# A change to a kernel

A Trainium2 kernel in raw Bass. Each change is traced through the code before it is run; then its result is given, and at the end why.

## The inputs

From the reference program:

~~~python
D_MODEL = 1024
BATCH = 1
SEQ = 256
DEPTH = 1
CHUNK = 64
Q_BLOCK = 128
HEAD_DIM = 64
N_HEADS_A = 8
N_HEADS_B = 8
N_IDX_HEADS = 8
IDX_DIM = 64
MAX_SELECTED_KEYS = 256
ROT_DIM = HEAD_DIM // 4
ROPE_THETA = 500000.0
N_EXPERTS = 32
TOP_K = 4
D_EXPERT = D_MODEL
SWIGLU_LIMIT = 7.0
SWIGLU_ALPHA = 1.702
EXPERT_BLOCK = 256
RMS_EPS = 1e-6
PROJ_WIDTHS = (N_HEADS_A * HEAD_DIM, HEAD_DIM, HEAD_DIM, N_IDX_HEADS * IDX_DIM, IDX_DIM, N_IDX_HEADS, N_HEADS_B * HEAD_DIM, N_HEADS_B * HEAD_DIM, N_HEADS_B * HEAD_DIM, D_MODEL, D_MODEL)
D_PROJ = sum(PROJ_WIDTHS)
kernel_name = 'hybrid_dsa_stickbreak_moe_block'
_drawn_inputs = setup_inputs
def setup_inputs(seed: int = 0) -> dict:
    key = jax.random.key(seed)
    ks = jax.random.split(key, 16)
    def normal(k, shape, scale):
        return jax.random.normal(k, shape, jnp.float32) * scale
    L = DEPTH
    wa = N_HEADS_A * HEAD_DIM
    wb = N_HEADS_B * HEAD_DIM
    return {
        'x': normal(ks[0], (BATCH, SEQ, D_MODEL), 1.0),
        'norm_mix_g': 1.0 + normal(ks[1], (L, D_MODEL), 0.02),
        'w_in': normal(ks[2], (L, D_MODEL, D_PROJ), D_MODEL ** -0.5),
        'q_norm_g': 1.0 + normal(ks[3], (L, HEAD_DIM), 0.02),
        'k_norm_g': 1.0 + normal(ks[4], (L, HEAD_DIM), 0.02),
        'w_proj_a': normal(ks[5], (L, wa, D_MODEL), wa ** -0.5),
        'w_proj_b': normal(ks[6], (L, wb, D_MODEL), wb ** -0.5),
        'w_out': normal(ks[7], (L, D_MODEL, D_MODEL), D_MODEL ** -0.5),
        'norm_ffn_g': 1.0 + normal(ks[8], (L, D_MODEL), 0.02),
        'w_router': normal(ks[9], (L, D_MODEL, N_EXPERTS), D_MODEL ** -0.5),
        'b_router': normal(ks[10], (L, N_EXPERTS), 0.01),
        'w_gate_up': normal(ks[11], (L, N_EXPERTS, D_MODEL, 2 * D_EXPERT), D_MODEL ** -0.5),
        'b_gate_up': normal(ks[12], (L, N_EXPERTS, 2 * D_EXPERT), 0.01),
        'w_down': normal(ks[13], (L, N_EXPERTS, D_EXPERT, D_MODEL), D_EXPERT ** -0.5),
        'b_down': normal(ks[14], (L, N_EXPERTS, D_MODEL), 0.01),
    }
def setup_inputs(seed=0):
    import zlib
    import numpy as np
    out = dict(_drawn_inputs(seed))
    spreads = {}
    factors = {'q_norm_g': 7.078, 'k_norm_g': 5.212, 'b_gate_up': 8.0, 'b_down': 8.0}
    for name, (base, spread) in spreads.items():
        noise = np.random.default_rng([zlib.crc32(name.encode()), seed]).standard_normal(out[name].shape)
        drawn = base * np.exp(spread * noise) if base else spread * noise
        out[name] = jnp.asarray(drawn.astype(out[name].dtype))
    for name, factor in factors.items():
        out[name] = (out[name] * factor).astype(out[name].dtype)
    return out
~~~

## The kernel

This version passes the check below. Parts that the changes do not touch are left out, as marked.

~~~python
from contextlib import ExitStack
import numpy as np
import concourse.bass as bass
from concourse import mybir
F32 = mybir.dt.float32
BF16 = mybir.dt.bfloat16
I32 = mybir.dt.int32
U32 = mybir.dt.uint32
ALU = mybir.AluOpType
ACT = mybir.ActivationFunctionType
AX_X = mybir.AxisListType.X
P = 128
D = 1024
KC = D // P
SEQ = 256
TB = SEQ // P
HD = 64
# ... lines 18 to 27 left out
GU, DN = 4, 2
# ... lines 29 to 40 left out
HSCALE = HD ** -0.5
QA, KA, VA, QI, KI, WI = 0, 512, 576, 640, 1152, 1216
QB, KB, VB, GA, GB = 1224, 1736, 2248, 2760, 3784
NTM = 1224
C_ID, C_SLOT, C_ADM, C_CAUSAL, C_OFF, C_EYE = 0, 128, 256, 768, 1152, 1156
# ... lines 46 to 49 left out
def shape_constants():
# ... lines 51 to 53 left out
    c[:, C_ID:C_ID + P] = p == q
# ... lines 55 to 77 left out
def hybrid_block(nc, x, norm_mix_g, w_in, q_norm_g, k_norm_g, w_proj_a, w_proj_b, w_out,
                 norm_ffn_g, w_router, b_router, w_gate_up, b_gate_up, w_down, b_down, consts, out):
    with ExitStack() as ctx:
        def sb(name, shape, dt=F32):
            return ctx.enter_context(nc.sbuf_tensor(name, shape, dt))
        def sem(name):
            return ctx.enter_context(nc.semaphore(name))
# ... lines 85 to 88 left out
        X = sb("X", [P, TB, D])
        norm_pair = sb("norm_pair", [P, 4096])
        XR = norm_pair[:, 0:2048].rearrange("p (b n) -> p b n", b=TB)
        XT = norm_pair[:, 2048:4096].rearrange("p (k t) -> p k t", k=KC)
# ... lines 93 to 98 left out
        G = gflat.rearrange("p (c r t) -> p c r t", c=KC, r=2)
# ... lines 100 to 102 left out
        wide_router = once[:, 832:832 + KC * NE + P - NE]
        tab = once[:, 1184:1312].bitcast(BF16).rearrange("p (a q) -> p a q", a=2)
        qg = once[:, 1312:1440].rearrange("p (a d) -> p a d", a=2)
        gst = once[0:2 * KC, 1440:1568]
        br = once[:, 1568:1600]
        mhalf = once[:, 1600:1618]
        SC = att[:, 0:512].rearrange("p (b t) -> p b t", b=TB)
        MB = att[:, 512:1024].rearrange("p (b t) -> p b t", b=TB)
        OAT = att[:, 1024:2048].rearrange("p (j t) -> p j t", j=NP2)
# ... lines 112 to 123 stand in the diff
        KBT = slot(6, 1024, 1024).rearrange("p (j t) -> p j t", j=NP2)
        QIT = slot(7, 0, 1024).rearrange("p (j t) -> p j t", j=NP2)
        KIT = slot(7, 1024, 256)
        SPt = slot(7, 1280, 768).rearrange("p (r c) -> p r c", r=2)
        W1 = slot(8)
        W2 = slot(9)
        TM = ring[:, 2048 * 10:2048 * 10 + TB * NTM].rearrange("p (b n) -> p b n", b=TB)
        NT = ring[:, 23040:23808].rearrange("p (r c) -> p r c", r=2)
        ET = ring[:, 23808:24576].rearrange("p (r c) -> p r c", r=2)
# ... lines 133 to 157 left out
        before, every = tab[:, 0, :], tab[:, 1, :]
# ... lines 159 to 161 left out
        ident = cst[:, C_ID:C_ID + P]
# ... lines 163 to 170 left out
        sinp = cst_once[:, C_SIN - C_KEPT:][:, 0:TB * RH].rearrange("p (b r) -> p b r", b=TB)
        off = cst[:, C_OFF:C_OFF + 4]
        eye3 = cst[0:3 * NE, C_EYE:C_EYE + NE]
        Pp = ctx.enter_context(nc.psum_tensor("Pp", [P, 2, 512], F32))
        Ap = ctx.enter_context(nc.psum_tensor("Ap", [P, 4, 512], F32))
        Bp = ctx.enter_context(nc.psum_tensor("Bp", [P, 2, 512], F32))
        Gps, Ups, Yps, Tps = Pp[:, 0, :], Pp[:, 1, :], Bp[:, 0, :], Bp[:, 1, :]
        Rps = Bp[:, 0, 0:3 * NE].rearrange("p (z e) -> p z e", z=3)
        in_c, in_id, in_v, in_b, in_r = (sem(n) for n in ("in_c", "in_id", "in_v", "in_b", "in_r"))
# ... lines 180 to 186 stand in the diff
        v_chain = sem("v_chain")
        a_chain = sem("a_chain")
        g_chain = sem("g_chain")
        bias_ok, a_bsp, v_bsp = sem("bias_ok"), sem("a_bsp"), sem("v_bsp")
        in_g, p_half, m_gn, a_gn = sem("in_g"), sem("p_half"), sem("m_gn"), sem("a_gn")
        a_sq, v_ms, p_rt, v_xr = sem("a_sq"), sem("v_ms"), sem("p_rt"), sem("v_xr")
        g_tab, g_wr, v_hs = sem("g_tab"), sem("g_wr"), sem("v_hs")
        m_xt, a_xt, v_xt = sem("m_xt"), sem("a_xt"), sem("v_xt")
        m_half, a_half = sem("m_half"), sem("a_half")
        v_roti, v_rota = sem("v_roti"), sem("v_rota")
        m_ti, v_ti, m_ta, v_ta = sem("m_ti"), sem("v_ti"), sem("m_ta"), sem("v_ta")
        m_sc, a_relu, v_sum = sem("m_sc"), sem("a_relu"), sem("v_sum")
        m_lg, v_lg, a_ex, v_pr = sem("m_lg"), sem("v_lg"), sem("a_ex"), sem("v_pr")
        m_pt, v_pt, m_pv, v_pv = sem("m_pt"), sem("v_pt"), sem("m_pv"), sem("v_pv")
        m_bz, a_bl, v_bs = sem("m_bz"), sem("a_bl"), sem("v_bs")
        m_bc, v_ba, a_bp, m_bv, a_bo = sem("m_bc"), sem("v_ba"), sem("a_bp"), sem("m_bv"), sem("a_bo")
        a_sig, m_mg, v_mg, m_wo = sem("a_sig"), sem("m_mg"), sem("v_mg"), sem("m_wo")
        m_lr, v_tk, a_ge, v_as, m_rk, v_rk = (sem(n) for n in ("m_lr", "v_tk", "a_ge", "v_as", "m_rk", "v_rk"))
        m_g, a_g, v_gp = sem("m_g"), sem("a_g"), sem("v_gp")
        last_half = sem("last_half")
        m_g0, d_x0, gu_first = sem("m_g0"), sem("d_x0"), sem("gu_first")
        d_oh, m_ga, d_xt, m_gu = sem("d_oh"), sem("m_ga"), sem("d_xt"), sem("m_gu")
        a_xg, m_tx = sem("a_xg"), sem("m_tx")
        d_gm, a_sg, d_act, m_ht, d_ht = sem("d_gm"), sem("a_sg"), sem("d_act"), sem("m_ht"), sem("d_ht")
        d_loc, d_pg = sem("d_loc"), sem("d_pg")
        m_gt, a_gt, m_y, a_y = sem("m_gt"), sem("a_gt"), sem("m_y"), sem("a_y")
        o_full, o_pe, o_dve, o_act, o_loc = (sem(n) for n in ("o_full", "o_pe", "o_dve", "o_act", "o_loc"))
        m_end, v_out, a_out, outs = sem("m_end"), sem("v_out"), sem("a_out"), sem("outs")
# ... lines 215 to 218 left out
        def uview(u, n=512):
            flat = slot(2, 0, 4096) if u == 2 else unit[:, u % 2, :]
            return flat[:, 0:8 * n].rearrange("p (k n) -> p k n", k=8)
# ... lines 222 to 224 left out
        units = [[(uview(0), cols(QI, 512))],
                 [(uview(1, 200)[:, :, 0:72], cols(KI, 72)), (uview(1, 200)[:, :, 72:200], cols(KA, 128))],
                 [(uview(2), cols(QA, 512))], [(uview(3), cols(QB, 512))], [(uview(4), cols(KB, 512))],
                 [(uview(5), cols(VB, 512))], [(uview(6), cols(GA, 512))], [(uview(7), cols(GA + 512, 512))],
                 [(uview(8), cols(GB, 512))], [(uview(9), cols(GB + 512, 512))],
# ... lines 230 to 237 left out
        places = [more[:, :, :].rearrange("p a n -> p (a n)"), two_slots(4), two_slots(5), two_slots(3),
                  att_pair[:, 0:4096], unit[:, 1, :], two_slots(0), unit[:, 0, :], two_slots(1), two_slots(2),
                  norm_pair[:, :], gate_rest[:, 2048:6144]]
# ... lines 241 to 248 left out
            return sum(by_rows(i) for i in range(e + 1))
        def features(t, k):
            return t[:, (k // 4) * 512:(k // 4 + 1) * 512].rearrange("p (m j h) -> p m h j", m=2, h=2)[:, (k % 4) // 2, k % 2, :]
        def first_tokens(r):
            return (Tps[:, 0:256], Yps[:, 256:512])[r].rearrange("p (c s) -> p c s", c=4)
        def full_count(turn):
            halves = (turn % PLACES in HALVED) + (turn % PLACES == 0 and turn >= PLACES)
            return 16 * (turn // PLACES + 1 + halves)
        def at_slots(k):
            return ((k % 4) * 2 + k // 4) * SLOTS
# ... lines 259 to 271 stand in the diff
            def load(turn, full=None):
                e, i = use[turn]
                src = gu_src(e, i) if i < GU else dn_src(e, i - GU)
                sp.dma_start(places[turn % PLACES], src).then_inc(full or place_full[turn % PLACES], 16)
            for u in range(11):
                if u >= 3:
                    sp.wait_ge(m_half, 4 if u == 3 else 2 if u == 4 else 2 * (u - 1))
                if u:
                    load_unit(u)
                else:
                    load_first_unit()
# ... lines 283 to 289 stand in the diff
                    sp.dma_start(WR[:, :, :], w_router[0].rearrange("(k p) n -> p k n", p=P)).then_inc(in_r, 16)
                if u >= 5 and u < 8:
                    load_unit(u + 6)
                if u == 4:
                    sp.dma_start(gpair[:, :].rearrange("p (s h) -> p s h", h=2),
                                 norm_ffn_g[0].rearrange("(s p h) -> p s h", p=P, h=2)).then_inc(in_gp, 16)
                if u == 9:
                    load(0)
            def released(turn):
# ... lines 299 to 301 left out
                elif i == GU - 1:
                    sp.wait_ge(m_gu, e0 + 1)
                elif i < TURNS - 1:
# ... lines 305 to 307 left out
            def load_half(turn, h, full=None):
                e, i = use[turn]
                src = gu_src(e, i) if i < GU else dn_src(e, i - GU)
                part = slice(2048 * h, 2048 * h + 2048)
                sp.dma_start(places[turn % PLACES][:, part], src[:, part])\
# ... lines 313 to 317 left out
            sp.wait_ge(m_mg, KC)
# ... lines 319 to 357 left out
                released(turn)
                load(turn)
            released(LAST)
            load_half(LAST, 0, last_half)
            load_half(LAST, 1)
            for b in range(TB):
                sp.wait_ge(v_out, b + 1)
                sp.dma_start(out[0, b * P:(b + 1) * P, 0:512], X[:, b, 0:512]).then_inc(outs, 16)
            sp.wait_ge(outs, 64)
# ... lines 367 to 372 stand in the diff
            nc.gpsimd.memset(ONEB[:, :], 1.0).then_inc(bias_ok, 1)
            nc.gpsimd.memset(wide_router[:, KC * NE:], 0.0)
            def inverse_root(n, count, c):
                pool.wait_ge(v_ms, count)
                nc.gpsimd.tensor_tensor(sm[:, 40 + c:40 + c + n], sm[:, 20 + c:20 + c + n], mhalf[:, 0:n], ALU.pow)\
                    .then_inc(p_rt, 1)
            pool.wait_ge(p_half, 1)
            inverse_root(1, 1, 0)
            inverse_root(1, 2, 1)
# ... lines 382 to 386 left out
            nc.gpsimd.tensor_tensor(WR[:, :, :], WR[:, :, :], g_neg.unsqueeze(2).to_broadcast([P, KC, NE]), ALU.mult)\
                .then_inc(g_wr, 1)
            pool.wait_ge(in_gp, 16)
            nc.gpsimd.tensor_tensor(gpair[:, :], gpair[:, :], mhalf[:, 0:KC], ALU.mult).then_inc(g_pr, 1)
# ... lines 391 to 393 left out
        def _(pe):
            mm, tr = nc.tensor.matmul, nc.tensor.transpose
            nhalf = [0]
            def half_bank():
                h = nhalf[0]
                if h >= 2:
                    pe.wait_ge(a_half, h - 1)
                return Pp[:, h % 2, :]
            def close_half(ins):
                ins.then_inc(m_half, 1)
                nhalf[0] += 1
            def token_half(u, b, n):
                if b == 0:
# ... lines 407 to 412 stand in the diff
            def column_half(u, hf):
                if hf == 0:
                    pe.wait_ge(unit_in[u], 16)
                bank = half_bank()
                for t in range(2):
                    for k in range(KC):
                        c = (2 * hf + t) * P
                        last = mm(bank[:, t * SEQ:(t + 1) * SEQ], uview(u)[:, k, c:c + P], XT[:, k, :],
                                  start=k == 0, stop=k == KC - 1)
                close_half(last)
            pe.wait_ge(in_id, 16)
# ... lines 424 to 449 stand in the diff
            def query_key_transposes(q0, kbank):
                for b in range(TB):
                    for j in range(NP2):
                        tr(Ap[:, q0 + j // 2, (j % 2) * SEQ + b * P:(j % 2) * SEQ + (b + 1) * P],
                           TM[:, b, (QI if q0 == 0 else QA) + j * P:][:, 0:P], ident)
                    last = tr(kbank[:, b * P:(b + 1) * P], KD[:, b, 0:P] if q0 == 0 else KD[:, b, P:2 * P], ident)
                return last
            pe.wait_ge(v_roti, 1)
            query_key_transposes(0, Ap[:, 2, :]).then_inc(m_ti, 1)
            def head_products(qT, kT, b, base, nk):
                for j in range(NP2):
                    for r in range(2):
                        h = slice(64 * r, 64 * r + 64)
                        if nk == SEQ:
                            dst = Ap[:, 2 * r + j // 2, (j % 2) * SEQ:(j % 2 + 1) * SEQ]
                        else:
                            dst = Ap[:, base + r, j * P:(j + 1) * P]
                        last = mm(dst, qT[h, j, b * P:(b + 1) * P], kT[h, 0:nk], start=True, stop=True)
                return last
            def b_logits(p):
                if p >= 1:
                    pe.wait_ge(a_bo, p)
                for r in range(2):
                    h = slice(64 * r, 64 * r + 64)
                    mm(Bp[:, r, 0:SEQ], KBT[h, p, 0:P], QBT[h, p, :], start=True, stop=False, skip_group_check=True)
                for r in range(2):
                    h = slice(64 * r, 64 * r + 64)
                    last = mm(Bp[:, r, SEQ:384], KBT[h, p, P:SEQ], QBT[h, p, P:SEQ], start=False, stop=False,
                              skip_group_check=True)
                last.then_inc(m_bz, 1)
            def b_sums(p):
                pe.wait_ge(v_bs, p + 1)
                for r in range(2):
                    mm(Bp[:, r, 0:384], lneg, SPt[:, r, :], start=False, stop=False, skip_group_check=True)
                    last = mm(Bp[:, r, P:SEQ], oneg, SPt[:, r, SEQ:384], start=False, stop=True,
                              skip_group_check=True)
                last.then_inc(m_bc, 1)
            def b_values(p):
                pe.wait_ge(a_bp, p + 1)
                for r in range(2):
                    c = slice((2 * p + r) * HD, (2 * p + r + 1) * HD)
                    mm(Bp[64 * r:64 * r + 64, 0, 0:SEQ], VBt[:, 0, c], ET[:, r, 0:SEQ], start=True, stop=False,
                       skip_group_check=True)
                for r in range(2):
                    c = slice((2 * p + r) * HD, (2 * p + r + 1) * HD)
                    last = mm(Bp[64 * r:64 * r + 64, 0, P:SEQ], VBt[:, 1, c], ET[:, r, SEQ:384], start=False,
                              stop=True, skip_group_check=True)
                last.then_inc(m_bv, 1)
            def turn_probabilities(b, count):
# ... lines 499 to 502 left out
                for r in range(2):
                    for kb in range(b + 1):
                        for j in range(NP2):
                            c = (r * NP2 + j) * nk + kb * P
                            last = tr(Ap[:, r * (b + 1) + kb, j * P:(j + 1) * P], W1[:, c:c + P], ident)
                last.then_inc(m_pt, 1)
            def a_values(b, bank, count):
                pe.wait_ge(v_pt, count)
                for kb in range(b + 1):
                    for r in range(2):
                        c = (r * (b + 1) + kb) * 512
                        last = mm(Ap[64 * r:64 * r + 64, bank, :], TM[:, kb, VA:VA + HD], W2[:, c:c + 512],
                                  start=kb == 0, stop=kb == b, skip_group_check=True)
# ... lines 516 to 524 left out
            query_key_transposes(2, Bp[:, 0, :]).then_inc(m_ta, 1)
# ... lines 526 to 560 left out
            for c in range(KC):
                if c >= 2:
                    pe.wait_ge(v_mg, c - 1)
                else:
                    pe.wait_ge(a_half, nhalf[0] - 1 + c)
                for ab, (u, o) in enumerate(((10, OAT), (11, OBT))):
                    pe.wait_ge(unit_in[u], 16)
                    for j in range(NP2):
                        last = mm(Pp[:, c % 2, ab * SEQ:(ab + 1) * SEQ], urows(u)[:, j, c * P:(c + 1) * P],
                                  o[:, j, :], start=j == 0, stop=j == NP2 - 1)
                last.then_inc(m_mg, 1)
            def out_projection(b, hf, c0=0, c1=KC):
                for c in range(c0, c1):
# ... lines 574 to 577 left out
                    last = mm(Ap[:, 2 * b + hf, :], XT[:, c, b * P:(b + 1) * P],
                              urows(12 + c // 4)[:, c % 4, hf * 512:(hf + 1) * 512], start=c == 0, stop=c == KC - 1)
                if c1 == KC:
                    last.then_inc(m_wo, 1)
            def turn_h(b, i):
                pe.wait_ge(v_hs, 2 * b + i + 1)
                bank = Bp[:, i, :] if b == 0 else Ap[:, i, :]
                for k in range(4 * i, 4 * i + 4):
                    last = tr(bank[:, (k % 4) * P:(k % 4 + 1) * P], X[:, b, k * P:(k + 1) * P], ident)
                last.then_inc(m_xt, 1)
            def router_products(b, i):
                pe.wait_ge(a_xt, 9 + 2 * b + i)
                for k in range(4 * i, 4 * i + 4):
                    last = mm(Pp[:, 0, b * P:(b + 1) * P], XT[:, k, b * P:(b + 1) * P],
                              wide_router[:, k * NE:k * NE + P],
                              start=k == 0, stop=k == KC - 1, skip_group_check=True)
# ... lines 594 to 605 left out
            out_projection(1, 1, 4, KC)
            pe.wait_ge(g_tab, 1)
            pe.wait_ge(v_as, 1)
            mm(Rps[:, 0, :], before, AS[:, 0, :], start=True, stop=True, skip_group_check=True).then_inc(m_rk, 1)
            router_products(1, 0)
            turn_h(1, 1)
            def gather_first(b, r):
                for k in range(4 * r, 4 * r + 4):
                    last = mm(first_tokens(r)[:, k % 4, :], features(X[:, b, :], k), OH[:, b, :],
                              start=b == 0 and k == 0, stop=b == 1, skip_group_check=True)
                return last
            def biases():
                for q in range(4):
                    mm((Gps, Ups)[q // 2][64 * (q % 2):64 * (q % 2) + 64, :], SELE[:, :],
                       bias3[:, q * 512:(q + 1) * 512], start=True, stop=False, skip_group_check=True)
# ... lines 621 to 628 left out
            mm(Rps[:, 2, :], every, AS[:, 1, :], start=False, stop=True, skip_group_check=True).then_inc(m_rk, 1)
# ... lines 630 to 666 left out
            def down(w, s, bank=Yps, turned=hT, c0=0, c1=4):
                for c in range(c0, c1):
                    for hf in range(2):
                        last = mm(bank[64 * hf:64 * hf + 64, :], turned[:, c, s, :],
                                  w[:, c * 1024 + hf * 512:][:, 0:512], start=s == 0 and c == 0,
                                  stop=s == DN - 1 and c == 3, skip_group_check=True)
                return last
            def turn_gates():
                tr(Gps[:, 0:P], PG[:, 0, :], ident)
                return tr(Gps[:, P:SEQ], PG[:, 1, :], ident)
            def scatter(b, start=False, stop=False, gates=GT):
                for hf in range(2):
                    h = slice(64 * hf, 64 * hf + 64)
                    last = mm(Ap[:, 2 * b + hf, :], gates[h, b * P:(b + 1) * P], ysb[h, :],
                              start=start, stop=stop, skip_group_check=True)
# ... lines 682 to 691 left out
            def add_h():
                for b in range(TB):
                    for hf in range(2):
                        mm(Ap[:, 2 * b + hf, :], ident, X[:, b, hf * 512:(hf + 1) * 512], start=False, stop=False,
                           skip_group_check=True)
# ... lines 697 to 701 left out
            def overflow():
                with pe.Fori(0, NE) as e:
                    with pe.Fori(0, OB) as j:
# ... lines 705 to 710 left out
                        for k in range(KC):
# ... lines 712 to 725 left out
            def gate_up_expert(e):
# ... lines 727 to 732 left out
                for k in range(KC):
# ... lines 734 to 740 left out
                    if k == KC - 1:
                        last.then_inc(m_gu, 1)
                    elif k % 2:
                        last.then_inc(gu_used, 1)
            def expert(e):
# ... lines 746 to 755 left out
                elif e != BREAK:
# ... lines 757 to 812 left out
        def _(dve):
            V = nc.vector
            chain = [0]
            def link(ins):
                chain[0] += 1
                ins.then_inc(v_chain, 1)
                dve.wait_ge(v_chain, chain[0])
            def rsqrt(ss, n, width, count):
                v, y, t = (sm[:, i:i + n] for i in (20, 40, 60))
                V.tensor_scalar(v, ss, 1.0 / width, EPS, ALU.mult, ALU.add).then_inc(v_ms, 1)
                dve.wait_ge(p_rt, count)
                link(V.tensor_tensor(t, y, y, ALU.mult))
                link(V.tensor_tensor(t, t, v, ALU.mult))
                link(V.tensor_scalar(t, t, -0.5, 1.5, ALU.mult, ALU.add))
                link(V.tensor_tensor(y, y, t, ALU.mult))
                return y
            def rotate(view, nheads):
                tmp = RT.rearrange("p a t -> p (a t)")[:, 0:2 * TB * nheads * ROT].rearrange(
                    "p (z b h r) -> p z b h r", z=2, b=TB, h=nheads)
                for b in range(TB):
# ... lines 833 to 836 left out
                    V.tensor_tensor(tmp[:, 1, b, :, 0:RH], view[:, b, :, RH:ROT], nb, ALU.mult)
                    link(V.tensor_tensor(tmp[:, 1, b, :, RH:ROT], view[:, b, :, 0:RH], pb, ALU.mult))
                for b in range(TB):
                    last = V.tensor_tensor(view[:, b, :, 0:ROT], tmp[:, 0, b], tmp[:, 1, b], ALU.add)
                return last
            def root_correction(b, count):
                v, y, t = (sm[:, i + b:i + b + 1] for i in (20, 40, 60))
                dve.wait_ge(p_rt, count)
                link(V.scalar_tensor_tensor(out=t, in0=y, scalar=y, in1=v, op0=ALU.mult, op1=ALU.mult))
# ... lines 846 to 865 stand in the diff
                V.tensor_tensor(BG[r, :], BG[r, :], bias3[r, :], ALU.subtract).then_inc(v_bsp, 1)
            dve.wait_ge(a_half, 4)
            dve.wait_ge(in_c, 32)
            qi9 = TM[:, :, QI:QI + 9 * HD].rearrange("p b (h d) -> p b h d", h=9)
            link(rotate(qi9, 9))
            for b in range(TB):
                last = V.tensor_copy(KD[:, b, 0:P].rearrange("p (r d) -> p r d", r=2),
                                     TM[:, b:b + 1, KI:KI + HD].to_broadcast([P, 2, HD]))
            wis = sm[:, 100:116].rearrange("p (b h) -> p b h", b=TB)
            link(last)
            link(V.tensor_scalar(wis, TM[:, :, WI:WI + NH], NH ** -0.5, None, ALU.mult))
# ... lines 877 to 880 left out
            V.tensor_copy(QIT, Ap[:, 0:2, :].rearrange("p a (j t) -> p (a j) t", j=2))
            V.tensor_copy(KIT, Ap[:, 2, 0:SEQ]).then_inc(v_ti, 1)
            dve.wait_ge(a_half, 6)
            dve.wait_ge(in_v, 48)
            link(V.tensor_scalar(qg[:, 0, :], qg[:, 0, :], HSCALE, None, ALU.mult))
            for b in range(TB):
                qk = TM[:, b, 0:9 * HD]
                link(V.tensor_tensor(MB[:, :, :].rearrange("p b s -> p (b s)")[:, 0:512], qk[:, 0:512], qk[:, 0:512],
                                     ALU.mult))
                V.tensor_reduce(sm[:, 120 + 9 * b:128 + 9 * b],
                                MB[:, :, :].rearrange("p b s -> p (b s)").rearrange("p (h d) -> p h d", h=NH),
                                AX_X, ALU.add)
                link(V.tensor_tensor(SC[:, 0, 0:HD], qk[:, 512:576], qk[:, 512:576], ALU.mult))
                link(V.tensor_reduce(sm[:, 128 + 9 * b:129 + 9 * b], SC[:, 0, 0:HD], AX_X, ALU.add))
            y = rsqrt(sm[:, 120:138], 18, HD, 3)
            for b in range(TB):
                q9 = TM[:, b, 0:9 * HD].rearrange("p (h d) -> p h d", h=9)
                link(V.tensor_tensor(q9, q9, y[:, 9 * b:9 * b + 9].unsqueeze(2).to_broadcast([P, 9, HD]), ALU.mult))
                V.tensor_tensor(q9[:, 0:8, :], q9[:, 0:8, :], qg[:, 0:1, :].to_broadcast([P, 8, HD]), ALU.mult)
                link(V.tensor_tensor(q9[:, 8:9, :], q9[:, 8:9, :], qg[:, 1:2, :], ALU.mult))
            link(rotate(TM[:, :, 0:9 * HD].rearrange("p b (h d) -> p b h d", h=9), 9))
            for b in range(TB):
                last = V.tensor_copy(KD[:, b, P:2 * P].rearrange("p (r d) -> p r d", r=2),
                                     TM[:, b:b + 1, KA:KA + HD].to_broadcast([P, 2, HD]))
            last.then_inc(v_rota, 1)
            def index_scores(b, nk, count):
                dve.wait_ge(a_relu, count)
                prev = adm[:, b, 0:nk]
                for j in range(NP2):
                    for r in range(2):
                        hh = r * 4 + j
                        link(V.scalar_tensor_tensor(out=SC[:, b, 0:nk], in0=W1[:, hh * nk:(hh + 1) * nk],
                                                    scalar=wis[:, b, 2 * j + r:2 * j + r + 1], in1=prev,
                                                    op0=ALU.mult, op1=ALU.add))
                        prev = SC[:, b, 0:nk]
                dve.sem_inc(v_sum, 1)
            def select_keys(b, nk):
                top = sm[:, 140:148]
                for _ in range(SEL // 8):
                    link(V.max(top, SC[:, b, 0:nk]))
                    link(V.match_replace(SC[:, b, 0:nk], top, SC[:, b, 0:nk], TAKEN))
                link(V.tensor_scalar(MB[:, b, 0:nk], SC[:, b, 0:nk], -2e38, NEG, ALU.is_gt, ALU.mult))
            def mask_logits(b, nk, src, count):
                dve.wait_ge(m_lg, count)
                L = W1[:, 0:NH * nk].rearrange("p (h s) -> p h s", h=NH)
                link(V.tensor_tensor(L, src, MB[:, b:b + 1, 0:nk].to_broadcast([P, NH, nk]), ALU.add))
                link(V.tensor_reduce(sm[:, 0:8], L, AX_X, ALU.max))
                V.tensor_scalar(sm[:, 8:16], sm[:, 0:8], -1.0, None, ALU.mult).then_inc(v_lg, 1)
            def normalise(nk, count):
                dve.wait_ge(a_ex, NH * count)
                link(V.reciprocal(sm[:, 148:156], sm[:, 80:88]))
                L = W1[:, 0:NH * nk].rearrange("p (h s) -> p h s", h=NH)
                V.tensor_tensor(L, L, sm[:, 148:156].unsqueeze(2).to_broadcast([P, NH, nk]), ALU.mult)\
                    .then_inc(v_pr, 1)
            def b_softplus(p):
                dve.wait_ge(a_bl, p + 1)
                link(V.scalar_tensor_tensor(out=SPt, in0=Bp[:, :, 0:384], scalar=0.0, in1=ET, op0=ALU.max, op1=ALU.add))
# ... lines 938 to 942 left out
            def b_argument(p):
                dve.wait_ge(m_bc, p + 1)
                V.scalar_tensor_tensor(out=NT, in0=Bp[:, :, 0:384], scalar=0.0,
                                       in1=causal.unsqueeze(1).to_broadcast([P, 2, 384]),
                                       op0=ALU.min, op1=ALU.add).then_inc(v_ba, 1)
            def out_of_bank(sem_, count, dst, src, done):
                dve.wait_ge(sem_, count)
                V.tensor_copy(dst, src).then_inc(done, 1)
            index_scores(1, SEQ, 1)
            dve.wait_ge(m_ta, 1)
            V.tensor_copy(QAT[:, :, :], Ap[:, 2:4, :].rearrange("p a (j t) -> p (a j) t", j=2))
            V.tensor_copy(KAT[:, :], Bp[:, 0, 0:SEQ]).then_inc(v_ta, 1)
# ... lines 955 to 957 left out
            mask_logits(1, SEQ, Ap[:, :, :].rearrange("p a (j s) -> p (a j) s", j=2), 1)
# ... lines 959 to 963 left out
            out_of_bank(m_pt, 1, W2, Ap[:, :, :].rearrange("p a n -> p (a n)"), v_pt)
            b_softplus(2)
            b_argument(2)
            out_of_bank(m_pv, 1, OAT[:, :, P:SEQ], Ap[:, 0, :].rearrange("p (j q) -> p j q", j=NP2), v_pv)
            mask_logits(0, P, Ap[:, 2:4, :].rearrange("p a (j s) -> p (a j) s", j=NP2), 2)
# ... lines 969 to 971 left out
            out_of_bank(m_pt, 2, W2[:, 0:1024], Ap[:, 0:2, :].rearrange("p a n -> p (a n)"), v_pt)
            out_of_bank(m_pv, 2, OAT[:, :, 0:P], Ap[:, 2, :].rearrange("p (j q) -> p j q", j=NP2), v_pv)
            for c in range(KC):
# ... lines 975 to 977 left out
                link(V.tensor_tensor(gc, gc, Pp[:, c % 2, :], ALU.mult))
                V.tensor_tensor(XT[:, c, :], G[:, c, 0, :], G[:, c, 1, :], ALU.add).then_inc(v_mg, 1)
            dve.wait_ge(v_mg, KC)
# ... lines 981 to 984 left out
            def add_residual(b, hf):
                dve.wait_ge(m_wo, 2 * b + hf + 1)
                h = X[:, b, hf * 512:(hf + 1) * 512]
                V.tensor_tensor(h, h, Ap[:, 2 * b + hf, :], ALU.add).then_inc(v_hs, 1)
                dve.wait_ge(v_hs, 2 * b + hf + 1)
            def sum_squares(b, hf):
                h = X[:, b, hf * 512:(hf + 1) * 512]
                link(V.tensor_tensor_reduce(gm, h, h, 1.0, 0.0, ALU.mult, ALU.add, sm[:, 2 * b + hf:2 * b + hf + 1]))
            def guard_sum(b):
                link(V.tensor_scalar(sm[:, 2 * b:2 * b + 1], sm[:, 2 * b:2 * b + 1], EPS * D, None, ALU.add))
            def mean_square(b):
                V.tensor_scalar(sm[:, 20 + b:21 + b], sm[:, 2 * b + 1:2 * b + 2], sm[:, 2 * b:2 * b + 1], 1.0 / D, ALU.add,
                                ALU.mult).then_inc(v_ms, 1)
            def route(b):
                dve.wait_ge(m_lr, b + 1)
                link(V.scalar_tensor_tensor(out=LGT[:, b, :], in0=Pp[:, 0, b * P:b * P + NE], scalar=nrm[:, b:b + 1],
                                            in1=br[:, :], op0=ALU.mult, op1=ALU.add))
                link(V.max(M8[:, b, :], LGT[:, b, :]))
                link(V.memset(M8[:, b, TOPK:8], NEVER))
                link(V.match_replace(MRK[:, b, :], M8[:, b, :], LGT[:, b, :], TAKEN))
# ... lines 1005 to 1007 left out
            def rank_block(b):
                dve.wait_ge(m_rk, b + 1)
                link(V.scalar_tensor_tensor(out=RK[:, :, b], in0=Rps[:, b, :], scalar=1.0, in1=AS[:, b, :],
                                            op0=ALU.add, op1=ALU.mult))
            def select_block(b, rank):
                return V.tensor_scalar(OH[:, b, :], slots[:, 0:SLOTS], rank, nrm[:, b:b + 1], ALU.is_equal, ALU.mult)
            def gates(b):
                dve.wait_ge(a_ge, b + 1)
                link(V.tensor_tensor_reduce(EX[:, b, :], EX[:, b, :], AS[:, b, :], 1.0, 0.0, ALU.mult, ALU.add,
                                            sm[:, 4 + b:5 + b]))
                link(V.reciprocal(sm[:, 6 + b:7 + b], sm[:, 4 + b:5 + b]))
                V.tensor_scalar(GPAD[:, b, 0:NE], EX[:, b, :], sm[:, 6 + b:7 + b], None, ALU.mult)
                V.tensor_scalar(GPAD[:, b, 64:64 + NE], EX[:, b, :], sm[:, 6 + b:7 + b], None, ALU.mult)
                return V.tensor_scalar(GE[:, :, b], EX[:, b, :], sm[:, 6 + b:7 + b], None, ALU.mult)
# ... lines 1022 to 1030 left out
            root_correction(0, 4)
# ... lines 1032 to 1037 left out
            root_correction(1, 5)
# ... lines 1039 to 1041 left out
            link(V.tensor_reduce(sm[:, 150:151], Rps[:, 2, :], AX_X, ALU.max))
            V.tensor_copy(CNT[:, 0:1], sm[:, 150:151]).then_inc(v_rk, 1)
# ... lines 1044 to 1078 left out
            def swiglu_expert(e, gm=gm):
# ... lines 1080 to 1083 left out
                V.scalar_tensor_tensor(out=tu, in0=u1, scalar=1.0, in1=gm, op0=ALU.add, op1=ALU.mult)\
# ... lines 1085 to 1091 left out
            def overflow():
                dve.wait_ge(m_gt, BREAK)
                with dve.Fori(0, NE) as e:
                    with dve.Fori(0, OB) as j:
# ... lines 1096 to 1110 left out
                        V.scalar_tensor_tensor(out=tu, in0=u1, scalar=1.0, in1=gm, op0=ALU.add, op1=ALU.mult)\
# ... lines 1112 to 1150 left out
            for b in range(TB):
                dve.wait_ge(m_end, b + 1)
                V.tensor_copy(X[:, b, 0:512], Ap[:, 2 * b, :]).then_inc(v_out, 1)
        @block.scalar
        def _(act):
            A = nc.scalar.activation
            nh = [0]
            def evacuate(*parts):
                act.wait_ge(m_half, nh[0] + 1)
                bank = Pp[:, nh[0] % 2, :]
                for i, (dst, a, n, scale) in enumerate(parts):
                    src = bank[:, a:a + n]
                    if len(dst.shape) == 3:
                        src = src.rearrange("p (j t) -> p j t", t=dst.shape[2])
                    ins = A(dst, src, ACT.Copy, scale=scale)
                ins.then_inc(a_half, 1)
# ... lines 1167 to 1174 stand in the diff
            for b in range(TB):
                act.wait_ge(m_xt, 2 * b + 1)
                for k in range(4):
                    A(XT[:, k, b * P:(b + 1) * P], Ap[:, 2 * b, k * P:(k + 1) * P], ACT.Copy,
# ... lines 1179 to 1186 stand in the diff
                evacuate_keys(b)
            act.wait_ge(v_bsp, 2)
            A(bias3[64:96, :], BG[64:96, :], ACT.Copy).then_inc(a_bsp, 1)
            evacuate((TM[:, 0, QA:QA + 512], 0, 512, 1.0))
            A(bias3[32:64, :], BG[32:64, :], ACT.Copy).then_inc(a_bsp, 1)
            evacuate((TM[:, 1, QA:QA + 512], 0, 512, 1.0))
            act.wait_ge(a_bsp, 3)
            act.wait_ge(v_bsp, 3)
            A(bias3[64:96, :], BG[64:96, :], ACT.Copy).then_inc(bias_ok, 1)
            def relu(b, n, count):
                act.wait_ge(m_sc, count)
                A(W1[:, 0:n], Ap[:, 0:n // 512, :].rearrange("p a n -> p (a n)"), ACT.Relu).then_inc(a_relu, 1)
            def b_log(p):
                act.wait_ge(m_bz, p + 1)
                A(ET, Bp[:, :, 0:384], ACT.Abs).then_inc(a_chain, 1)
                act.wait_ge(a_chain, 2 * p + 1)
                A(ET, ET, ACT.Exp, scale=-1.0).then_inc(a_chain, 1)
                act.wait_ge(a_chain, 2 * p + 2)
                A(ET, ET, ACT.Ln, bias=1.0).then_inc(a_bl, 1)
            def b_exp(p):
                act.wait_ge(v_ba, p + 1)
                A(ET, NT, ACT.Exp).then_inc(a_bp, 1)
            def b_out(p):
                act.wait_ge(m_bv, p + 1)
                A(OBT[:, p, :], Bp[:, 0, 0:SEQ], ACT.Copy).then_inc(a_bo, 1)
            def a_exp(nk, count):
                act.wait_ge(v_lg, count)
                for h in range(NH):
                    A(W1[:, h * nk:(h + 1) * nk], W1[:, h * nk:(h + 1) * nk], ACT.Exp, bias=sm[:, 8 + h:9 + h],
                      accum_out=sm[:, 80 + h:81 + h]).then_inc(a_ex, 1)
            def gate_half(u, hf):
                ab, c = (u - 6) // 2, 4 * ((u - 6) % 2) + 2 * hf
                evacuate((G[:, c:c + 2, ab, :], 0, 512, 1.0))
            evacuate((QBT[:, 0:2, :], 0, 512, HSCALE))
            relu(1, 2048, 1)
            evacuate((QBT[:, 2:4, :], 0, 512, HSCALE))
            evacuate((KBT[:, 0:2, :], 0, 512, 1.0))
            act.wait_ge(v_sum, 1)
            relu(0, 1024, 2)
            evacuate((KBT[:, 2:4, :], 0, 512, 1.0))
            evacuate((VBt[:, 0, :], 0, 512, 1.0))
            b_log(0)
            evacuate((VBt[:, 1, :], 0, 512, 1.0))
# ... lines 1230 to 1251 left out
            for i in range(4):
                gi = G[:, 2 * i:2 * i + 2, :, :].rearrange("p c r t -> p (c r t)")
                A(gi, gi, ACT.Sigmoid).then_inc(a_sig, 1)
            for b in range(TB):
                for i in range(2):
                    act.wait_ge(m_xt, 5 + 2 * b + i)
                    bank = Bp[:, i, :] if b == 0 else Ap[:, i, :]
                    A(XT[:, 4 * i:4 * i + 4, b * P:(b + 1) * P], bank.rearrange("p (k t) -> p k t", k=4), ACT.Copy)\
                        .then_inc(a_xt, 1)
            for b in range(TB):
                act.wait_ge(v_tk, b + 1)
                A(EX[:, b, :], EX[:, b, :], ACT.Exp).then_inc(a_ge, 1)
            act.wait_ge(m_g, 1)
            A(GT, Bp[:, 0, 0:SEQ], ACT.Copy).then_inc(a_g, 1)
            def expert(e):
                act.wait_ge(d_gm, e + 1)
                A(sg, gm, ACT.Sigmoid, scale=ALPHA).then_inc(a_sg, 1)
                if e + 1 < NE and by_rows(e + 1):
                    act.wait_ge(m_ga, e + 2)
                    A(xg, Tps, ACT.Copy).then_inc(a_xg, 1)
                act.wait_ge(m_gt, e + 1)
                A(GT, Gps[:, 0:SEQ], ACT.Copy).then_inc(a_gt, 1)
                act.wait_ge(m_y, e + 1)
                A(ysb, Yps, ACT.Copy).then_inc(a_y, 1)
            def overflow():
                with act.Fori(0, NE) as e:
                    with act.Fori(0, OB) as j:
                        n = e * OB + j
                        act.wait_ge(o_dve, n * 5 + 3)
                        A(sg, gm, ACT.Sigmoid, scale=ALPHA).then_inc(o_act, 1)
                        act.wait_ge(o_pe, n * 6 + 5)
                        A(ysb, Yps, ACT.Copy).then_inc(o_act, 1)
                        act.wait_ge(o_pe, n * 6 + 6)
                        A(GT, Gps[:, 0:SEQ], ACT.Copy).then_inc(o_act, 1)
# ... lines 1286 to 1291 left out
            def last_experts():
                e, n = NE - 2, NE - 1
                act.wait_ge(d_gm, e + 1)
                A(sg, gm, ACT.Sigmoid, scale=ALPHA).then_inc(a_sg, 1)
                act.wait_ge(m_ga, n + 1)
                A(xg, Tps, ACT.Copy).then_inc(a_xg, 1)
                act.wait_ge(m_gt, e + 1)
                A(GT, Gps[:, 0:SEQ], ACT.Copy).then_inc(a_gt, 1)
                act.wait_ge(d_gm, n + 1)
                A(sg, gm_last, ACT.Sigmoid, scale=ALPHA).then_inc(a_sg, 1)
                act.wait_ge(m_gt, n + 1)
                act.wait_ge(d_act, n + 1)
                A(GT_last, Gps[:, 0:SEQ], ACT.Copy).then_inc(a_gt, 1)
                act.wait_ge(m_y, e + 1)
                A(ysb, Yps, ACT.Copy).then_inc(a_y, 1)
                act.wait_ge(m_y, n + 1)
                A(ysb, Ups, ACT.Copy).then_inc(a_y, 1)
# ... lines 1309 to 1311 left out
            for b in range(TB):
                act.wait_ge(m_end, b + 1)
                A(X[:, b, 512:D], Ap[:, 2 * b + 1, :], ACT.Copy).then_inc(a_out, 1)
                act.wait_ge(a_out, b + 1)
                act.dma_start(out[0, b * P:(b + 1) * P, 512:D], X[:, b, 512:D]).then_inc(outs, 16)
_INS = ["x", "norm_mix_g", "w_in", "q_norm_g", "k_norm_g", "w_proj_a", "w_proj_b", "w_out", "norm_ffn_g",
        "w_router", "b_router", "w_gate_up", "b_gate_up", "w_down", "b_down"]
def kernel(**inputs):
# ... lines 1320 to 1323 left out
    for name in _INS + ["consts"]:
# ... lines 1325 to 1331 left out
~~~

## The check

Each version is built for the chip and then run in the instruction-level simulator with its race detector on. The run must end, and the outputs must be finite and agree with the reference within bounds. A version can fail by a data race, a semaphore race, a deadlock, NaN or inf, wrong values, a read of memory that it has not written, or a refusal by the build. The simulator fills memory that was never written with NaN and refuses most reads of bytes that still belong to an earlier tile.

## Change 1, to the kernel above

~~~diff
--- before.py
+++ after.py
@@ -112,12 +112,15 @@
         OBT = sb("OBT", [P, NP2, SEQ])
         bias3 = sb("bias3", [3 * NE, 2 * FF], BF16)
         BG = norm_pair[:, 0:2048]
+        squares, every_one = norm_pair[:, 0:1024], norm_pair[:, 1024:1152]
+        root_diag = norm_pair[:, 1152:1408].rearrange("p (b q) -> p b q", b=TB)
         WR = wide_router[:, 0:KC * NE].rearrange("p (k e) -> p k e", k=KC)
         gains = sb("gains", [P, 2 * KC])
         g_mix, g_neg = gains[:, 0:KC], gains[:, KC:2 * KC]
         gpair = sb("gpair", [P, KC])
         sm = sb("sm", [P, 160])
         nrm = sm[:, 62:64]
+        first_scale = sm[:, 100:102]
         def slot(s, a=0, n=2048):
             return ring[:, 2048 * s + a:2048 * s + a + n]
         QBT = slot(6, 0, 1024).rearrange("p (j t) -> p j t", j=NP2)
@@ -180,7 +183,8 @@
         y_zero, in_bd = sem("y_zero"), sem("in_bd")
         in_x = [sem(f"in_x{b}") for b in range(TB)]
         unit_in = [sem(f"unit_in{u}") for u in range(14)]
-        first_lo, first_hi = sem("first_lo"), sem("first_hi")
+        first_in = [sem(f"first_in{i}") for i in range(4)]
+        one_ok, v_dg, m_rb, m_first, v_sx = (sem(n) for n in ("one_ok", "v_dg", "m_rb", "m_first", "v_sx"))
         place_full = [sem(f"place_full{i}") for i in range(PLACES)]
         gu_used, dn_used = sem("gu_used"), sem("dn_used")
         in_gp, g_pr = sem("in_gp"), sem("g_pr")
@@ -259,13 +263,13 @@
         block = ctx.enter_context(nc.Block())
         @block.sync
         def _(sp):
+            sp.dma_start(ident, consts[:, C_ID:C_ID + P]).then_inc(in_id, 16)
             for b in range(TB):
                 sp.dma_start(X[:, b, :], x[0, b * P:(b + 1) * P, :]).then_inc(in_x[b], 16)
-            sp.dma_start(ident, consts[:, C_ID:C_ID + P]).then_inc(in_id, 16)
             def load_first_unit():
                 dst, src = units[0][0]
-                sp.dma_start(dst[:, 0:4, :], src[:, 0:4, :]).then_inc(first_lo, 16)
-                sp.dma_start(dst[:, 4:KC, :], src[:, 4:KC, :]).then_inc(first_hi, 16)
+                for i in range(4):
+                    sp.dma_start(dst[:, 2 * i:2 * i + 2, :], src[:, 2 * i:2 * i + 2, :]).then_inc(first_in[i], 16)
             def load_unit(u):
                 for dst, src in units[u]:
                     sp.dma_start(dst, src).then_inc(unit_in[u], 16)
@@ -283,7 +287,7 @@
                     sp.dma_start(cst[:, P:], consts[:, P:C_KEPT]).then_inc(in_c, 16)
                     sp.dma_start(cst_once, consts[:, C_KEPT:]).then_inc(in_c, 16)
                 if u == 2:
-                    sp.wait_ge(m_xt, 4)
+                    sp.wait_ge(m_rb, 1)
                     for s in range(3):
                         sp.dma_start(BG[32 * s:32 * s + 32, :], b_gate_up[0]).then_inc(in_b, 16)
                 if u == 3:
@@ -367,6 +371,7 @@
         @block.gpsimd
         def _(pool):
             nc.gpsimd.memset(mhalf[:, :], -0.5).then_inc(p_half, 1)
+            nc.gpsimd.memset(every_one, 1.0).then_inc(one_ok, 1)
             pool.dma_start(qg[:, 0, :], q_norm_g.partition_broadcast(P)[:, 0, :]).then_inc(in_v, 16)
             pool.dma_start(qg[:, 1, :], k_norm_g.partition_broadcast(P)[:, 0, :]).then_inc(in_v, 16)
             pool.dma_start(br[:, :], b_router.partition_broadcast(P)[:, 0, :]).then_inc(in_v, 16)
@@ -407,6 +412,8 @@
                     pe.wait_ge(unit_in[u], 16 * len(units[u]))
                 bank = half_bank()
                 for k in range(KC):
+                    if u == 1 and b == 0:
+                        pe.wait_ge(v_sx, k + 1)
                     last = mm(bank[:, 0:n], XT[:, k, b * P:(b + 1) * P], uview(u, n)[:, k, :],
                               start=k == 0, stop=k == KC - 1)
                 close_half(last)
@@ -424,26 +431,37 @@
             pe.wait_ge(in_g, 32)
             tr(Bp[:, 1, 0:2 * KC], gst[:, :], ident[0:2 * KC, 0:2 * KC]).then_inc(m_gn, 1)
             for b in range(TB):
-                pe.wait_ge(v_xr, b + 1)
+                pe.wait_ge(in_x[b], 16)
                 for i in range(2):
                     for k in range(4 * i, 4 * i + 4):
-                        last = tr(Ap[:, 2 * b + i, (k % 4) * P:(k % 4 + 1) * P], XR[:, b, k * P:(k + 1) * P], ident)
+                        last = tr(Ap[:, 2 * b + i, (k % 4) * P:(k % 4 + 1) * P], X[:, b, k * P:(k + 1) * P], ident)
                     last.then_inc(m_xt, 1)
-            def first_half(b):
-                bank = half_bank()
+            def root_rows():
+                pe.wait_ge(one_ok, 1)
+                pe.wait_ge(v_dg, 1)
+                for b in range(TB):
+                    last = mm(Bp[:, 0, b * P:(b + 1) * P], every_one, root_diag[:, b, :], start=True, stop=True,
+                              skip_group_check=True)
+                last.then_inc(m_rb, 1)
+            def first_unit():
                 for k in range(KC):
                     if k < 4:
-                        pe.wait_ge(a_xt, 4 * b + k + 1)
+                        pe.wait_ge(a_xt, 4 + k + 1)
                     if k == 4:
-                        pe.wait_ge(v_xt, b + 1)
-                    if b == 0 and k == 0:
-                        pe.wait_ge(first_lo, 16)
-                    if b == 0 and k == 4:
-                        pe.wait_ge(first_hi, 16)
-                    last = mm(bank, XT[:, k, b * P:(b + 1) * P], uview(0)[:, k, :], start=k == 0, stop=k == KC - 1)
-                close_half(last)
-            for b in range(TB):
-                first_half(b)
+                        pe.wait_ge(v_xt, TB)
+                    if k % 2 == 0:
+                        pe.wait_ge(first_in[k // 2], 16)
+                    for b in range(TB):
+                        last = mm(Pp[:, b, :], XT[:, k, b * P:(b + 1) * P], uview(0)[:, k, :],
+                                  start=k == 0, stop=k == KC - 1)
+                        if k == KC - 1:
+                            last.then_inc(m_half, 1)
+                        elif b == 1:
+                            last.then_inc(m_first, 1)
+                    if k == 1:
+                        root_rows()
+                nhalf[0] = 2
+            first_unit()
             for u, n in ((1, 200), (2, 512)):
                 for b in range(TB):
                     token_half(u, b, n)
@@ -846,20 +864,28 @@
                 link(V.scalar_tensor_tensor(out=nrm[:, b:b + 1], in0=t, scalar=-3.0, in1=y, op0=ALU.add, op1=ALU.mult))
             def mean_of_square(b):
                 V.tensor_scalar(sm[:, 20 + b:21 + b], sm[:, b:b + 1], 1.0 / D, EPS, ALU.mult, ALU.add).then_inc(v_ms, 1)
-            dve.wait_ge(in_x[0], 16)
-            link(V.tensor_tensor_reduce(XR[:, 0, :], X[:, 0, :], X[:, 0, :], 1.0, 0.0, ALU.mult, ALU.add, sm[:, 0:1]))
-            mean_of_square(0)
-            root_correction(0, 1)
-            dve.wait_ge(a_sq, 1)
-            mean_of_square(1)
-            V.tensor_scalar(XR[:, 0, :], X[:, 0, :], nrm[:, 0:1], None, ALU.mult).then_inc(v_xr, 1)
-            root_correction(1, 2)
-            V.tensor_scalar(XR[:, 1, :], X[:, 1, :], nrm[:, 1:2], None, ALU.mult).then_inc(v_xr, 1)
+            for b in range(TB):
+                dve.wait_ge(in_x[b], 16)
+                link(V.tensor_tensor_reduce(squares, X[:, b, :], X[:, b, :], 1.0, 0.0, ALU.mult, ALU.add,
+                                            sm[:, b:b + 1]))
+                mean_of_square(b)
             dve.wait_ge(a_gn, 1)
             for b in range(TB):
                 dve.wait_ge(m_xt, 2 * b + 2)
                 V.tensor_tensor(XT[:, 4:KC, b * P:(b + 1) * P], Ap[:, 2 * b + 1, :].rearrange("p (k t) -> p k t", k=4),
                                 g_mix[:, 4:KC].unsqueeze(2).to_broadcast([P, 4, P]), ALU.mult).then_inc(v_xt, 1)
+            dve.wait_ge(in_id, 16)
+            for b in range(TB):
+                root_correction(b, b + 1)
+                V.tensor_scalar(root_diag[:, b, :], ident, nrm[:, b:b + 1], None, ALU.mult)
+            V.tensor_scalar(first_scale, nrm, HSCALE, None, ALU.mult).then_inc(v_dg, 1)
+            dve.wait_ge(m_rb, 1)
+            for k in range(KC):
+                if k < KC - 1:
+                    dve.wait_ge(m_first, k + 1)
+                else:
+                    dve.wait_ge(m_half, TB)
+                V.tensor_tensor(XT[:, k, :], XT[:, k, :], Bp[:, 0, 0:SEQ], ALU.mult).then_inc(v_sx, 1)
             dve.wait_ge(a_bsp, 1)
             for q in (1, 2):
                 r = slice(32 * q, 32 * q + 32)
@@ -1167,8 +1193,6 @@
                 nh[0] += 1
             act.dma_start(gst[0:KC, :], norm_mix_g[0].rearrange("(k p) -> k p", p=P)).then_inc(in_g, 16)
             act.dma_start(gst[KC:2 * KC, :], norm_ffn_g[0].rearrange("(k p) -> k p", p=P)).then_inc(in_g, 16)
-            act.wait_ge(in_x[1], 16)
-            A(XR[:, 1, :], X[:, 1, :], ACT.Square, accum_out=sm[:, 1:2]).then_inc(a_sq, 1)
             act.wait_ge(m_gn, 1)
             A(gains[:, :], Bp[:, 1, 0:2 * KC], ACT.Copy, scale=-0.5).then_inc(a_gn, 1)
             act.wait_ge(a_gn, 1)
@@ -1179,8 +1203,9 @@
                       scale=g_mix[:, k:k + 1]).then_inc(a_xt, 1)
             def evacuate_keys(b):
                 evacuate((TM[:, b, KI:KI + 72], 0, 72, 1.0), (TM[:, b, KA:KA + 128], 72, 128, 1.0))
-            for b in range(TB):
-                evacuate((TM[:, b, QI:QI + 512], 0, 512, HSCALE))
+            act.wait_ge(v_dg, 1)
+            for b in range(TB):
+                evacuate((TM[:, b, QI:QI + 512], 0, 512, first_scale[:, b:b + 1]))
             act.wait_ge(in_b, 48)
             A(bias3[:, :], BG[0:3 * NE, :], ACT.Copy).then_inc(a_bsp, 1)
             for b in range(TB):
~~~

### Trace

1. Hunks in order.
   - New views: `squares` = norm_pair 0:1024, `every_one` = 1024:1152, `root_diag` = 1152:1408, `first_scale` = sm 100:102.
   - Semaphores: `first_lo`/`first_hi` become `first_in[0..3]`; `one_ok, v_dg, m_rb, m_first, v_sx` are new.
   - SP: `ident` loads before X; the first unit loads in four pieces; the BG load waits `m_rb` 1 instead of `m_xt` 4.
   - Pool: memset of `every_one`.
   - PE: `token_half(1, 0)` waits on `v_sx`; the transposes read X and wait `in_x[b]`; `root_rows` writes Bp bank 0; `first_unit` interleaves Pp banks 0 and 1.
   - DVE: both square sums, late root corrections, the diagonals, `first_scale`, then an in-place scaling of XT.
   - ACT: Square removed; wait `v_dg` added; the first evacuations take a per-partition scale.

2. Does the algebra hold? `root_correction` gives t = y·y·v, then (t − 3)·y, which is −2 times the refined inverse root. ACT makes `gains` with scale −0.5. XT after the transposes is raw x times −0.5g. The first unit is evacuated with `nrm * HSCALE`, one value per token, and in that output partitions are tokens, so x·g·root·HSCALE results, as before. For later units XT must be scaled by token along the free axis. `every_one.T @ root_diag[:, b, :]` gives, in every partition m, column q, the sum over p of 1·ident[p,q]·nrm[p] = nrm[q]. Columns b*128+q match XT's token order, so the values agree up to fp32 rounding.

3. Are the new bytes written before they are read, and not overlapped? `every_one`: Pool memset with `one_ok`, and PE waits `one_ok` 1. `squares` ends at 1024, so it does not touch the ones. `root_diag` ends at 1408, below XT at 2048. The diagonals read `ident` after DVE's `in_id` 16, and `nrm` after the `link` in `root_correction`. The `v_dg` increment rides on the `first_scale` write, a later instruction on the same FIFO engine than both diagonals. DVE is described as strict FIFO with a pipeline flush between operations, so its completion covers them for another engine's wait.

4. Can the BG load hit live bytes? BG is norm_pair 0:2048. SP waits `m_rb` 1, raised by the second `root_rows` matmul. Matmuls complete in program order, so both reads of the ones and diagonals are over. PE had waited `v_dg`, which follows both linked writes of `squares`. No printed line reads XR any more. The load is ordered after every use.

5. The small DVE state. b=0: wait `in_x[0]`, reduce into sm[0], link, write sm[20], `v_ms` 1. b=1: sm[1], link, sm[21], `v_ms` 2. Pool answers `inverse_root(1,1,0)` and `(1,2,1)` into sm[40] and sm[41], raising `p_rt` to 1 and 2. `root_correction(0,1)` and `(1,2)` wait for these. Totals stay 2, so the later `rsqrt(..., 3)` and corrections 4 and 5 keep their counts. Scratch sm[60], sm[61] and nrm 62:64 are disjoint. DVE's reads of v are behind `p_rt`, which Pool raises only after seeing `v_ms`.

6. Does `first_scale` collide with `wis` at sm 100:116? DVE writes `wis` only after `dve.wait_ge(a_half, 4)`; the ACT reads of `first_scale` belong to a_half 1 and 2. ACT waits `v_dg` 1 before reading. A [P,1] scale with `ACT.Copy` is the operand form ScalarE's affine step allows. Closed.

7. `first_unit` by hand. k=0: wait `a_xt` 5, meaning ACT has written all four b=0 chunks and b=1 chunk 0; `first_in[0]` 16; matmuls into Pp 0 and 1 with start; the b=1 one raises `m_first` to 1. k=1: `a_xt` 6, `m_first` 2, then `root_rows`. k=3: `a_xt` 8, the last value ACT produces in that phase. k=4: `v_xt` 2, `first_in[2]`. k=6: `first_in[3]`, `m_first` 7. k=7: b=0 raises `m_half` 1, b=1 raises it to 2. Each piece i covers chunks 2i and 2i+1. The two groups lie in different banks, so neither start clears the other's bits.

8. Does `root_rows` disturb anything? It writes Bp bank 0, columns 0:128 then 128:256, both with start. The second clears only bits; the first data stay and nothing accumulates. The gain transpose and ACT's read use Bp bank 1. The next printed Bp bank 0 writes by PE come after `token_half(1,0)`, which has waited `v_sx` 8, so DVE's reads are done.

9. The in-place scaling. DVE waits `m_rb` 1, then for k=0 `m_first` 1, for k=6 `m_first` 7, for k=7 `m_half` 2. Each value follows the b=1 matmul of that chunk, and the b=0 one precedes it in PE order, so no read is overtaken. ACT's writes of chunks 0..3 reach DVE through PE's `a_xt` wait. DVE's own writes of chunks 4..7 carry `v_xt`, seen by PE before `m_first` 5. One PSUM input and one SBUF input are legal. Could another increment satisfy `m_half` 2? The third comes from `token_half(1,0)`, which needs `v_sx` 8 first, and all are PE increments in order.

10. Does every later reader of XT see scaled data? `token_half(1,0)` waits `v_sx` 1 to 8, one per chunk, each covering both token blocks. `token_half(1,1)`, unit 2 and the column halves are later on PE. Covered.

11. Is there a wait cycle? PE at k=1 waits `v_dg`; DVE reaches it after `a_gn` 1, `m_xt` 2 and 4, `in_id` and `p_rt` 2, all fed by PE work before `first_unit`, ACT's early part, SP and Pool. ACT's `v_dg` wait stands after all eight `a_xt` copies. SP's `m_rb` wait comes after the first unit's pieces are issued. `in_b` then follows, which ACT needs only after evacuations 0 and 1. PE's third half waits `a_half` 1, available after `m_half` 1 and `v_dg`. SP's u=3 `m_half` 4 needs units 0 and 1, already issued. No cycle appears.

12. Banks and X. Ap bank 2b+i is closed by `m_xt` 2b+i+1; ACT reads the even banks, DVE the odd ones. Evacuation 0 reads Pp bank 0 after `m_half` 1, while PE writes bank 1. `nhalf[0] = 2` makes half 2 wait `a_half` 1, matching the two closed halves. X is raw when transposed and is changed only in `add_residual`, behind `m_wo`. The removed Square leaves no printed wait on `a_sq`, and none remains on `v_xr`. Net seven semaphores are added to roughly 130.

13. Weighing: no fault was found. The riskiest new access is the in-place XT scaling against the first unit's reads and the next unit's reads; `dve.wait_ge(m_first, k + 1)`, for k=7 `dve.wait_ge(m_half, TB)`, and `pe.wait_ge(v_sx, k + 1)` close it. What remains is slightly different rounding before key selection, and unseen lines. The forecast is that the version passes.

Verdict before the run: it passes the check (chance of passing: 90 in 100).

### Result

The version passed the check. It also gave the right result on a Trainium2 chip.

## Why change 1 passed

A near version deadlocked:

~~~text
DeadlockException: Deadlock detected!
simulate(): machine quiescent with 66 timeline(s) still parked — deadlock:
  core 0 I-4385: parked on SemWait { wait: SyncWait { sync_type: semaphore, id: 188, ant_name: Some("a_bl"), wait_mode: sem_ge_imm, wait_value: Some(2), wait_reg: None }, receive_overhead_ns: 7 }
  core 0 I-5366: parked on SemWait { wait: SyncWait { sync_type: semaphore, id: 168, ant_name: Some("m_half"), wait_mode: sem_ge_imm, wait_value: Some(13), wait_reg: None }, receive_overhead_ns: 8 }
[cut]
~~~

From that version to this one:

~~~diff
--- before.py
+++ after.py
@@ -455,8 +455,8 @@
                         last = mm(Pp[:, b, :], XT[:, k, b * P:(b + 1) * P], uview(0)[:, k, :],
                                   start=k == 0, stop=k == KC - 1)
-                        if b == 1:
+                        if k == KC - 1:
+                            last.then_inc(m_half, 1)
+                        elif b == 1:
                             last.then_inc(m_first, 1)
-                        elif k == KC - 1:
-                            last.then_inc(m_half, 1)
                     if k == 1:
                         root_rows()
@@ -882,5 +882,8 @@
             dve.wait_ge(m_rb, 1)
             for k in range(KC):
-                dve.wait_ge(m_first, k + 1)
+                if k < KC - 1:
+                    dve.wait_ge(m_first, k + 1)
+                else:
+                    dve.wait_ge(m_half, TB)
                 V.tensor_tensor(XT[:, k, :], XT[:, k, :], Bp[:, 0, 0:SEQ], ALU.mult).then_inc(v_sx, 1)
             dve.wait_ge(a_bsp, 1)
~~~

The easiest place to break was the hand-written count in `first_unit`. It leaves `half_bank` and sets `nhalf[0] = 2` itself, so it must raise `m_half` exactly twice. At k = 7 `if k == KC - 1: last.then_inc(m_half, 1)` comes first: b = 0 and b = 1 each raise it, giving 2, and `m_first` stops at 7. ACT's `evacuate` waits `m_half` at `nh[0] + 1`, one count per half.

The near version tested `if b == 1` first. The b = 1 product of k = 7 then raised `m_first` to 8, and `m_half` got 1. PE still counted two halves, so every later value was one short. The printed evacuations reach twelve with `VBt[:, 1, :]`; the next waits `m_half` 13, the parked value, with twelve increments from thirteen closed halves. The parked `a_bl` 2 is likely `b_softplus(1)` waiting for a `b_log(1)` queued behind that evacuation; ACT's order there is left out. The rule is the code's own: an absolute wait needs every increment it counts.

DVE's last trip waits `m_half` at `TB`, after both last readers of `XT[:, 7, :]`, before scaling in place. The third increment needs `v_sx` 8, so it cannot stand in. `pe.wait_ge(v_sx, k + 1)` then keeps the next unit off unscaled chunks.

The trace in hindsight. The forecast was right. Step 7 decided it, counting `m_first` to 7 and `m_half` to 1 and 2; step 12 tied that to `nhalf[0] = 2`, and step 9 closed the in-place scaling. Step 12 is false where it says X "is changed only in `add_residual`, behind `m_wo`": the closing copies `V.tensor_copy(X[:, b, 0:512], ...)` and `A(X[:, b, 512:D], ...)` write X too, behind `m_end`, long after the transposes, so nothing else moves. The pass settles the doubt in step 13 about rounding before key selection for the tested inputs, in the simulator and in the reported chip run. Steps 4 and 12 rested on printed lines only for the absence of other readers and waits.

To carry over. When a loop that closes two PSUM banks together replaces a counting helper, count the increments of the shared semaphore on the last trip for each bank, and compare them with the helper's counter and the consumer's absolute waits.
